# A change to a kernel

A Trainium2 kernel in raw Bass. Each change is traced through the code before it is run; then its result is given, and at the end why.

## The inputs

From the reference program:

~~~python
D_MODEL = 1024
BATCH = 1
SEQ = 256
DEPTH = 2
N_MEM = 256
BRANCH_WIDTH = 512
N_BRANCH = 3
MLA_HEADS = 8
MLA_NOPE = 64
MLA_ROPE = 32
MLA_QK = MLA_NOPE + MLA_ROPE
MLA_V = BRANCH_WIDTH // MLA_HEADS
Q_RANK = 384
KV_RANK = 256
ROPE_THETA = 10000.0
Q_BLOCK = 128
SG_CHUNK = 128
SG_GROUPS = 4
SG_WIDTH = BRANCH_WIDTH
X_HEADS = 4
X_HEAD_DIM = BRANCH_WIDTH // X_HEADS
D_FF = 2688
N_EXPERTS = 8
TOP_K = 2
D_FF_EXPERT = 3584
N_DENSE = (DEPTH + 1) // 2
N_MOE = DEPTH // 2
EPS = 1e-6
P_DQ = Q_RANK
P_DKV = KV_RANK
P_KR = MLA_ROPE
P_SG = 2 * SG_WIDTH
P_XQ = X_HEADS * X_HEAD_DIM
P_GATE = N_BRANCH * D_MODEL
P_TOTAL = P_DQ + P_DKV + P_KR + P_SG + P_XQ + P_GATE
SPLITS = [P_DQ, P_DQ + P_DKV, P_DQ + P_DKV + P_KR, P_DQ + P_DKV + P_KR + P_SG,
          P_DQ + P_DKV + P_KR + P_SG + P_XQ]
kernel_name = 'hybrid_mla_sgmlp_mem_moe_encoder'
~~~

The reference program's inputs, by name, type and shape:

~~~text
x: float32 [1, 256, 1024]
mem: float32 [1, 256, 1024]
positions: int32 [1, 256]
g_mix: float32 [2, 1024]
w_in: float32 [2, 1024, 5280]
g_q: float32 [2, 384]
g_kv: float32 [2, 256]
w_uq: float32 [2, 384, 768]
w_uk: float32 [2, 256, 512]
w_uv: float32 [2, 256, 512]
g_sg: float32 [2, 512]
w_s: float32 [2, 4, 128, 128]
b_s: float32 [2, 4, 128]
g_mem: float32 [1024]
w_mkv: float32 [2, 1024, 1024]
w_br: float32 [2, 3, 512, 1024]
b_gate: float32 [2, 3, 1024]
w_out: float32 [2, 1024, 1024]
g_ffn: float32 [2, 1024]
dense_w1: float32 [1, 1024, 2688]
dense_w3: float32 [1, 1024, 2688]
dense_w2: float32 [1, 2688, 1024]
w_router: float32 [1, 1024, 8]
moe_w1: float32 [1, 8, 1024, 3584]
moe_w3: float32 [1, 8, 1024, 3584]
moe_w2: float32 [1, 8, 3584, 1024]
g_final: float32 [1024]
~~~

## The kernel

This version passes the check below. Parts that the changes do not touch are left out, as marked.

~~~python
from contextlib import ExitStack
import numpy as np
import concourse.bass as bass
from concourse import mybir
F32 = mybir.dt.float32
F32R = mybir.dt.float32r
I32 = mybir.dt.int32
U32 = mybir.dt.uint32
ALU = mybir.AluOpType
ACT = mybir.ActivationFunctionType
# ... lines 11 to 19 stand in the diff
TWO_PI = 6.283185307179586
class Group:
    def __init__(self, bank, use, per=0):
        self.bank, self.use, self.per = bank, use, per
def plan_psum(depth, heads, x_heads, fcd, nblk):
    groups, used, turn = {}, [0] * 8, [0]
    def take(name, bank=None, among=(0, 1, 2, 3, 6, 7)):
        if bank is None:
            bank = among[turn[0] % len(among)]
            turn[0] += 1
        used[bank] += 1
# ... lines 31 to 37 stand in the diff
        for t in range(2):
            take(("mv", l, t))
        for n in range(4):
            take(("nT", 3 * l + 1, n))
        for name in ("cq", "ckv", "sv", "su", "qx"):
            for t in range(2):
                take((name, l, t))
# ... lines 45 to 60 left out
        for d in range(8):
            take(("unit", l, 0, d))
        for n in range(2):
            for t in range(2):
                take(("out", l, t, n))
        for n in range(4):
            take(("nT", 3 * l + 2, n))
# ... lines 68 to 73 stand in the diff
            turn[0] = 0
        else:
            take(("logits", l), bank=6)
            take(("rank", l), bank=7)
            take(("gather0", l, 0), bank=7)
            take(("gather0", l, 1), bank=6)
# ... lines 80 to 119 left out
def build(nc, x, mem, positions, g_mix, w_in, g_q, g_kv, w_uq, w_uk, w_uv, g_sg, w_s, b_s, g_mem,
          w_mkv, w_br, b_gate, w_out, g_ffn, dense_w1, dense_w3, dense_w2, w_router, moe_w1, moe_w3,
          moe_w2, g_final, out):
    DEPTH, D, PT = w_in.shape
    SEQ = x.shape[1]
    QR, KVR = g_q.shape[1], g_kv.shape[1]
    SG = g_sg.shape[1]
    G = w_s.shape[1]
    NBR, BW = w_br.shape[1], w_br.shape[2]
    NOPE, ROPE, H, XH = 64, 32, 8, 4
    QK = NOPE + ROPE
    FD, FE, NE = dense_w1.shape[2], moe_w1.shape[3], moe_w1.shape[1]
    T, KD = SEQ // P, D // P
    KB = BW // P
    FCD, FCM = FD // P, FE // P
    BD, BM = 2, 4
    ND, NM = -(-FCD // BD), FCM // BM
# ... lines 137 to 144 left out
    groups = plan_psum(DEPTH, H, XH, FCD, NM)
    with ExitStack() as ctx:
        def sb(name, shape, dt=F32):
            return ctx.enter_context(nc.sbuf_tensor(name, shape, dt))
        def sem(name):
            return ctx.enter_context(nc.semaphore(name))
        banks = [ctx.enter_context(nc.psum_tensor(f"bank{i}", [P, HALF], F32)) for i in range(8)]
# ... lines 152 to 156 left out
        x_sb = sb("x_sb", [P, T, D])
        hn = sb("hn", [P, T, D])
        hT = [sb(f"hT_{i}", [P, KD, SEQ], F32R) for i in ("hi", "lo")]
        mT = [sb(f"mT_{i}", [P, KD, SEQ], F32R) for i in ("hi", "lo")]
# ... lines 161 to 167 left out
        pbuf = sb("pbuf", [P, T * D])
        ident = sb("ident", [P, P])
# ... lines 170 to 173 left out
        n_vec = 2 * DEPTH * KD + KD + DEPTH * (3 + 2 + G) + DEPTH * NBR * KD
        cols = sb("cols", [P, n_vec])
        half_gate = sb("half_gate", [P, DEPTH * NBR * KD])
        inv_freq = sb("inv_freq", [P, ROPE // 2])
        pos_i = sb("pos_i", [P, T], I32)
# ... lines 179 to 187 stand in the diff
        rrec = sb("rrec", [P, 2, T])
        asum = sb("asum", [P, T, H])
        arec = sb("arec", [P, T, H])
        wrt = sb("wrt", [P, KD, NE])
# ... lines 192 to 203 left out
        scratch = raw[:, MIX_RAW:, :].rearrange("p n c -> p (n c)")
        q_sb = scratch[:, 0:T * H * QK].rearrange("p (t h d) -> p t h d", t=T, h=H)
        k_sb = scratch[:, 1536:1536 + T * H * QK].rearrange("p (t h d) -> p t h d", t=T, h=H)
        v_sb = scratch[:, 3072:3072 + T * BW].rearrange("p (t c) -> p t c", t=T)
        qT = scratch[:, 4096:4096 + H * SEQ].rearrange("p (h s) -> p h s", h=H)
        kT = scratch[:, 6144:6144 + H * SEQ].rearrange("p (h s) -> p h s", h=H)
        prob = pbuf[:, 0:2 * T * SEQ].rearrange("p (n t s) -> p n t s", n=2, t=T)
        probT = pbuf[:, 2 * T * SEQ:].rearrange("p (n t s) -> p n t s", n=2, t=T)
# ... lines 212 to 218 stand in the diff
        sv = sgv[:, :].rearrange("p (t c) -> p t c", t=T)
        bs_row = hn[:, 0, 0:G * P]
        ws_raw = hn[:, 1, 0:G * P].rearrange("p (g j) -> p g j", g=G)
        wsT = hn[:, 1, G * P:].rearrange("p (g j) -> p g j", g=G)
# ... lines 223 to 238 left out
        at, c_of = 0, {}
# ... lines 240 to 244 left out
        x_in = sem("x_in")
        mem_in = sem("mem_in")
# ... lines 247 to 252 left out
        raw_in = [sem(f"raw_in{i}") for i in range(RAW)]
        hi_ready = sem("hi_ready")
        lo_ready = sem("lo_ready")
# ... lines 256 to 260 left out
        squares = sem("squares")
        hn_ready = sem("hn_ready")
# ... lines 263 to 265 left out
        lat_inv = sem("lat_inv")
# ... lines 267 to 273 left out
        merged = sem("merged")
# ... lines 275 to 282 left out
        y_final = sem("y_final")
        def rows(w, c0, c1, r0=0, r1=None):
# ... lines 285 to 312 stand in the diff
                    mixer_piece(("gate", l, n, f), rows(wi, c0, c0 + W))
                    if f % 2 == 0:
                        mixer_piece(("br", l, n, f // 2), rows(w_br[l, n], f * W, (f + 2) * W))
# ... lines 316 to 322 stand in the diff
                    if b < ND:
                        z = min((b + 1) * BD * P, FD)
                        for name, w in (("w1", dense_w1), ("w3", dense_w3)):
                            piece((name, l, b), RAW, rows(w[j], b * BD * P, z))
                    if b:
                        piece(("w2", l, b - 1), RAW,
                              rows(dense_w2[j], 0, D, (b - 1) * BD * P, min(b * BD * P, FD)))
# ... lines 330 to 340 left out
        def raw_wait(eng, n):
            s = pieces[n][1]
            eng.wait_ge(raw_in[s], 16 * sum(len(p[2]) for p in pieces[:n + 1] if p[1] == s))
# ... lines 344 to 349 left out
        def full(eng, name, j=0):
            reached(eng, name, j)
            return banks[groups[name].bank]
        def read(eng, name, j=0):
            g = groups[name]
            eng.wait_ge(bank_free[g.bank], g.use + g.per * j)
        def free(ins, name):
# ... lines 357 to 367 stand in the diff
            for m, n in enumerate(split_order):
                key, slot = pieces[n][:2]
                old = [("piece",) + pieces[split_order[m - SPLIT]][0]] if m >= SPLIT else []
                for q in range(n - 1, -1, -1):
                    if pieces[q][1] == slot:
                        if pieces[q][3] is None:
                            old.append(pieces[q][0])
                        break
                if slot >= MIX_RAW:
                    old.append(("o", key[1], T - 1))
                if any(marks[o][0] >= limit for o in old):
                    return m
            return len(split_order)
        def job_room(name, after=0):
# ... lines 382 to 406 left out
        def _(pe):
            count, recording = 0, True
            def mark(ins, *names):
                nonlocal count
                count += 1
                ins.then_inc(products, 1)
                if recording:
                    for name in names:
                        marks[name] = [count, 0]
            def claim(name, j=0):
                g = groups[name]
                if g.use > 1:
                    pe.wait_ge(bank_free[g.bank], g.use - 1 + g.per * j)
                return banks[g.bank]
            def acc(bank, lhs, rhs, n):
# ... lines 422 to 429 stand in the diff
                return ins
            def weight(key, k):
                n = nth_piece[key]
                m = pieces[n][3]
                pe.wait_ge(lo_ready, m + 1)
# ... lines 435 to 440 left out
            def tok(t):
                return slice(t * P, (t + 1) * P)
            pe.wait_ge(consts, 1)
            pe.wait_ge(vecs_in, 16 * 7)
            b = claim("vecs")
            mark(nc.tensor.transpose(b[:, 0:n_vec], vec_rows, ident[0:n_vec, 0:n_vec]), "vecs")
            def transpose_rows(name, src, n):
                b = claim(name)
                for c in range(min(2, src.shape[2] // P - 2 * n)):
                    for t in range(T):
                        a = c * SEQ + t * P
# ... lines 452 to 462 stand in the diff
                        width = w[0].shape[2]
                        for t in range(T):
                            if k == 0:
# ... lines 466 to 495 stand in the diff
                transposed("qx", hT)
                pe.wait_ge(ws_in, 16 * (l + 1))
                b = claim(("wsT", l))
                for g in range(G):
                    ins = nc.tensor.transpose(b[:, tok(g)], ws_raw[:, g, :], ident[:, :])
                mark(ins, ("wsT", l))
# ... lines 502 to 546 left out
                for step in steps:
# ... lines 548 to 582 left out
                    elif kind in ("qT", "kT"):
# ... lines 584 to 586 left out
                        src = q_sb if kind == "qT" else k_sb
# ... lines 588 to 602 left out
                    else:
                        read(pe, ("apT", l, h))
                        w = BW // H
                        for t in range(T):
# ... lines 607 to 610 left out
                            ins = acc(banks[4 + t][:, h * w:(h + 1) * w], lambda k: probT[:, nth % 2, k, tok(t)],
                                      lambda k: v_sb[:, k, h * w:(h + 1) * w], T)
                            if h == H - 1:
                                mark(ins, ("o", l, t))
                for t in range(T):
                    read(pe, ("o", l, t))
                for n in range(2):
# ... lines 618 to 626 stand in the diff
                            if k == 0:
                                claim(name)
                            ins = acc3(banks[groups[name].bank][:, :], lambda a, q: mT[a][:, q, tok(t)],
                                       lambda a, q: w[a][:, q - 4 * k, :], range(4 * k, 4 * k + 4), k == 0, k == 1)
                            if k:
                                mark(ins, name, *([("piece", "out", l, n, k)] if t else []))
# ... lines 633 to 649 stand in the diff
                                       lambda a, k: hT[a][:, k, :], range(KD), True, True)
                            mark(ins, name, *([("piece", "w3", l, b_)] if cc == last else []))
                    def down(b_):
                        m = min(BD, FCD - b_ * BD)
                        w2 = weight(("w2", l, b_), m)
                        read(pe, ("up", l, b_ * BD + m - 1))
# ... lines 656 to 667 left out
                    for b_ in range(ND + 1):
                        if b_ < ND:
                            up(b_)
                        if b_:
                            down(b_ - 1)
            l = DEPTH - 1
            pe.wait_ge(router_in, 16)
# ... lines 675 to 680 stand in the diff
            mark(ins, ("logits", l))
            pe.wait_ge(consts, N_CONST)
            pe.wait_ge(mask_ready, 1)
            b = claim(("rank", l))
# ... lines 685 to 698 left out
            def job(j):
                def e_weight(kind, b_, half):
                    i = e_at[kind, b_, half]
                    pe.wait_ge(lo_ready, E0 + i + 1 + PER_E * j)
                    return [w[:, (E0 + i) % SPLIT, :].rearrange("p (k c) -> p k c", k=2 if kind == "w2" else 4)
                            for w in (whi, wlo)]
                def up(kind, name, b_):
# ... lines 706 to 768 left out
                    job(j)
# ... lines 770 to 784 stand in the diff
                    dst = raw[:, slot, offset:offset + chunks * width].rearrange("p (k c) -> p k c", k=chunks)
                    sp.dma_start(dst, src).then_inc(raw_in[slot], 16)
                    offset += chunks * width
                last_in[slot] = n
            def job_loads(j, e, first_job):
# ... lines 790 to 799 stand in the diff
                        r0 = (b * BM + half * BM // 2) * P
                        src = moe_w2[0, e, r0:r0 + BM // 2 * P, :]
                    else:
                        src = (moe_w1 if kind == "w1" else moe_w3)[0, e, half * D // 2:(half + 1) * D // 2,
                                                                  b * BM * P:(b + 1) * BM * P]
                    src = src.rearrange("(k p) c -> p k c", p=P)
                    dst = raw[:, slot, :].rearrange("p (k c) -> p k c", k=src.shape[1])
                    sp.dma_start(dst, src).then_inc(raw_in[slot], 16)
# ... lines 808 to 811 left out
            sp.dma_start(gf_row, g_final.partition_broadcast(P)).then_inc(gf_in, 16)
            sp.wait_ge(flag_ready, 1)
            overflow = sp.value_load(more[0:1, 0:1], min_val=0, max_val=1)
            with sp.If(overflow > 0):
                with sp.Fori(0, JOBS - NE) as e:
                    job_loads(e + NE, e, False)
            for t in range(T):
                sp.wait_ge(y_final, t + 1)
                sp.dma_start(out[0, t * P:(t + 1) * P, :], hn[:, t, :]).then_inc(stored, 16)
            sp.wait_ge(stored, 16 * T)
        @block.scalar
# ... lines 823 to 830 stand in the diff
                              v.rearrange("l (k p) -> (l k) p", p=P)).then_inc(vecs_in, 16)
            act.dma_start(vec_rows[c_of["gate"]:n_vec, :],
# ... lines 833 to 838 left out
            def hi_parts(m_end):
                nonlocal n_hi
                for m in range(n_hi, m_end):
                    n = split_order[m]
                    raw_wait(act, n)
                    if m >= SPLIT:
                        reached(act, ("piece",) + pieces[split_order[m - SPLIT]][0])
                    nc.scalar.activation(whi[:, m % SPLIT, 0:floats(n)], raw[:, pieces[n][1], 0:floats(n)],
                                         ACT.Copy).then_inc(hi_ready, 1)
                n_hi = max(n_hi, m_end)
# ... lines 849 to 863 stand in the diff
                    for c in range(2):
                        k = 2 * n + c
                        ins = nc.scalar.activation(dst[0][:, k, :], b[:, c * SEQ:(c + 1) * SEQ], ACT.Copy,
                                                   scale=cols[:, gain + k:gain + k + 1])
# ... lines 868 to 886 stand in the diff
                    nc.scalar.activation(cos_t[:, :, :], ang[:, 3, :, :], ACT.Sin).then_inc(trig, 1)
                for n in range(2):
                    hi_parts(room(("mk", l, n)))
                    b = full(act, ("mk", l, n))
                    free(nc.scalar.activation(mkT[:, 2 * n:2 * n + 2, :].rearrange("p h s -> p (h s)"), b[:, :],
                                              ACT.Copy), ("mk", l, n))
                hi_parts(room(("mv", l, 1), 1))
# ... lines 894 to 924 left out
                act.wait_ge(lat_inv, l + 1)
# ... lines 926 to 947 left out
                for step in steps:
# ... lines 949 to 969 left out
                    elif kind == "mo":
                        b = full(act, name)
                        nc.scalar.activation(yT[0][:, 1, step[1], :], b[:, 0:SEQ], ACT.Copy).then_inc(y_hi, 1)
# ... lines 973 to 979 left out
                for n in range(2):
                    hi_parts(room(("oT", l, n)))
                    b = full(act, ("oT", l, n))
                    nc.scalar.activation(yT[0][:, 0, 2 * n:2 * n + 2, :].rearrange("p h s -> p (h s)"), b[:, :],
                                         ACT.Copy).then_inc(y_hi, 1)
# ... lines 985 to 1005 stand in the diff
            def rows_T(name, n, j):
# ... lines 1007 to 1013 left out
            def expert(j):
                n_hi = 0
                def hi_parts(i_end):
                    nonlocal n_hi
                    for i in range(n_hi, i_end):
                        act.wait_ge(raw_in[i % RAW], 16 * (PER_E // RAW) * j + (e_base[i % RAW] + 16 * (i // RAW + 1)))
                        reached(act, ("e_piece",) + e_pieces[i - SPLIT], j if i >= SPLIT else j - 1)
                        nc.scalar.activation(whi[:, (E0 + i) % SPLIT, :], raw[:, i % RAW, :],
                                             ACT.Copy).then_inc(hi_ready, 1)
                    n_hi = max(n_hi, i_end)
# ... lines 1024 to 1048 left out
                free(nc.scalar.activation(y_sb[:, 0:HALF], b[:, :], ACT.Copy), ("ey", 0))
# ... lines 1050 to 1053 left out
            with act.If(overflow > 0):
                with act.Fori(NE, JOBS) as j:
# ... lines 1056 to 1062 stand in the diff
            def link(ins):
                nonlocal n_step
                n_step += 1
# ... lines 1066 to 1081 stand in the diff
                for m in range(n_lo, m_end):
                    n = split_order[m]
                    size = floats(n)
                    dve.wait_ge(hi_ready, m + 1)
# ... lines 1086 to 1097 stand in the diff
                    dve.wait_ge(hT_hi, 4 * i + n + 1)
                    for c in range(2):
                        k = 2 * n + c
                        ins = V.scalar_tensor_tensor(out=dst[1][:, k, :], in0=b[:, c * SEQ:(c + 1) * SEQ],
                                                     scalar=cols[:, gain + k:gain + k + 1],
                                                     in1=dst[0][:, k, :].bitcast(F32), op0=ALU.mult, op1=ALU.subtract)
                    free(ins, ("nT", i, n))
            b = full(dve, "vecs")
# ... lines 1106 to 1114 stand in the diff
            for t in range(T):
                link(V.tensor_scalar(ang[:, 0, t, :], inv_freq[:, :], pos_f[:, t:t + 1], None, ALU.mult))
# ... lines 1117 to 1120 left out
            for out_, shift in ((2, 0.0), (3, 0.25)):
# ... lines 1122 to 1127 left out
                for c in (C2, C3):
                    link(V.scalar_tensor_tensor(out=r, in0=k, scalar=-c, in1=r, op0=ALU.mult, op1=ALU.add))
                link(V.tensor_scalar(r, r, shift * TWO_PI, None, ALU.add))
                ins = V.tensor_scalar(r, r, 3.14159250, -3.14159250, ALU.min, ALU.max)
                if out_ == 2:
                    link(ins)
            ins.then_inc(angles, 1)
# ... lines 1135 to 1154 stand in the diff
                    free(V.tensor_copy(mv[:, t, :], b[:, :]), ("mv", l, t))
                lo_parts(room(("mv", l, 1), 1))
                norm_lo(3 * l + 1, hT, c_of["mix"] + l * KD)
                for name in ("cq", "ckv"):
                    lo_parts(room((name, l, 1)))
# ... lines 1160 to 1170 stand in the diff
                for n in range(2):
                    lo_parts(room(("su", l, n)))
                for n in range(2):
                    lo_parts(room(("qx", l, n)))
# ... lines 1175 to 1226 left out
                def unit_merge(n, d):
# ... lines 1228 to 1233 left out
                    first = n == 1
# ... lines 1235 to 1240 left out
                    if n == 0:
                        link(V.tensor_copy(mT[0][:, d, :], mixT[:, d, :]))
                        V.tensor_tensor(mT[1][:, d, :], mixT[:, d, :], mT[0][:, d, :].bitcast(F32),
                                        ALU.subtract).then_inc(merged, 1)
                for step in steps:
# ... lines 1246 to 1249 left out
                    if kind in ("ms", "as"):
# ... lines 1251 to 1255 left out
                        V.tensor_scalar(nmax[:, nth % 2, :], rmax[:, nth % 2, :], -(XS if kind == "ms" else QS), None,
                                        ALU.mult).then_inc(max_ready, 1)
# ... lines 1258 to 1297 left out
                for n in range(2):
                    lo_parts(room(("oT", l, n)))
# ... lines 1300 to 1303 left out
                for d in range(KD):
                    lo_parts(room(("unit", l, 0, d)))
# ... lines 1306 to 1321 stand in the diff
                        g = g32_d[:, c % 2, :]
                        part = [v[:, c // BD % 2, c % BD, :] for v in gated_d]
                        link(V.tensor_tensor(g, silu_d[:, c % 4, :], b[:, SEQ:2 * SEQ], ALU.mult))
                        link(V.tensor_copy(part[0], g))
                        free(V.tensor_tensor(part[1], g, part[0].bitcast(F32), ALU.subtract), ("up", l, c))
            l = DEPTH - 1
# ... lines 1328 to 1340 left out
            V.tensor_tensor(mask[:, :, :], hot[:, 0, :, :], hot[:, 1, :, :], ALU.add).then_inc(mask_ready, 1)
# ... lines 1342 to 1382 left out
            def expert(j):
                n_lo = 0
                def lo_parts(i_end):
                    nonlocal n_lo
                    for i in range(n_lo, i_end):
                        s = (E0 + i) % SPLIT
                        dve.wait_ge(hi_ready, PER_E * j + (E0 + i + 1))
                        V.tensor_tensor(wlo[:, s, :], raw[:, i % RAW, :], whi[:, s, :].bitcast(F32),
                                        ALU.subtract).then_inc(lo_ready, 1)
                    n_lo = max(n_lo, i_end)
# ... lines 1393 to 1419 left out
                for n in range(2):
                    for t in range(T):
# ... lines 1422 to 1425 left out
                        free(V.scalar_tensor_tensor(out=xs, in0=b[:, :], scalar=cur[:, 1, t:t + 1], in1=xs,
                                                    op0=ALU.mult, op1=ALU.add), name)
            with dve.Fori(0, NE) as j:
                expert(j)
            dve.wait_ge(flag_ready, 1)
            overflow = dve.value_load(more[0:1, 0:1], min_val=0, max_val=1)
# ... lines 1432 to 1441 stand in the diff
        'b_s', 'g_mem', 'w_mkv', 'w_br', 'b_gate', 'w_out', 'g_ffn', 'dense_w1', 'dense_w3', 'dense_w2',
        'w_router', 'moe_w1', 'moe_w3', 'moe_w2', 'g_final']
def kernel(**inputs):
# ... lines 1445 to 1448 left out
    for name in _INS:
        a = np.ascontiguousarray(inputs[name])
        arrays[f"in_{name}"] = a
        args.append(nc.dram_tensor(f"in_{name}", a.shape, mybir.dt.from_np(a.dtype), kind="ExternalInput").ap())
    args.append(nc.dram_tensor("out", inputs["x"].shape, F32, kind="ExternalOutput").ap())
    build(nc, *args)
    return run_bass_kernel_spmd(nc, [arrays], core_ids=[0]).results[0]["out"]
~~~

## The check

Each version is built for the chip and then run in the instruction-level simulator with its race detector on. The run must end, and the outputs must be finite and agree with the reference within bounds. A version can fail by a data race, a semaphore race, a deadlock, NaN or inf, wrong values, a read of memory that it has not written, or a refusal by the build. The simulator fills memory that was never written with NaN and refuses most reads of bytes that still belong to an earlier tile.

## Change 1, to the kernel above

~~~diff
--- before.py
+++ after.py
@@ -11,9 +11,10 @@
 AX_X = mybir.AxisListType.X
 P = 128
 CAP = 128
-RAW = 6
-MIX_RAW = 2
+RAW = 7
+MIX_RAW = 3
 SPLIT = 3
+MEM_AT = 6
 SLOT = 2048
 HALF = 512
 EPS = 1e-6
@@ -31,7 +32,7 @@
         groups[name] = Group(bank, used[bank])
     take("vecs")
     for l in range(depth):
-        for n in range(4):
+        for n in range(4 if l == 0 else 0):
             take(("nT", 3 * l, n))
         for n in range(2):
             take(("mk", l, n))
@@ -68,6 +69,8 @@
         turn[0] = 0
         if l % 2 == 0:
             for c in range(fcd):
+                for n in range(4 if c == MEM_AT else 0):
+                    take(("nT", 3 * l + 3, n), among=(0, 1, 2, 3))
                 take(("up", l, c), among=(0, 1, 2, 3))
             for n in range(4):
                 take(("y", l, n), bank=4 + n)
@@ -179,9 +182,9 @@
         pos_f = sb("pos_f", [P, T])
         cos_t = sb("cos_t", [P, T, ROPE // 2])
         sin_t = sb("sin_t", [P, T, ROPE // 2])
-        sumsq = sb("sumsq", [P, 8])
-        rin = sb("rin", [P, 8])
-        nr = sb("nr", [P, 3, 8])
+        sumsq = sb("sumsq", [P, 12])
+        rin = sb("rin", [P, 10])
+        nr = sb("nr", [P, 2, 10])
         rmax = sb("rmax", [P, 2, T])
         nmax = sb("nmax", [P, 2, T])
         rsum = sb("rsum", [P, 2, T])
@@ -212,7 +215,6 @@
         junk, pT_flat = pbuf[:, 0:2 * HALF], pbuf[:, 2 * HALF:]
         uT = junk.rearrange("p (g s) -> p g s", g=G)
         mixed = pT_flat.rearrange("p (t c) -> p t c", t=T)
-        mem_sb = pbuf[:, :].rearrange("p (t c) -> p t c", t=T)
         mixT = hn[:, :, :].rearrange("p t c -> p (t c)").rearrange("p (k s) -> p k s", k=KD)
         o_sb = cqkv[:, :, :].rearrange("p t c -> p (t c)")[:, 0:T * BW].rearrange(
             "p (t c) -> p t c", t=T)
@@ -285,28 +287,34 @@
             r1 = w.shape[0] if r1 is None else r1
             return w[r0:r1, c0:c1].rearrange("(k p) c -> p k c", p=P)
         pieces, nth_piece = [], {}
-        def piece(key, slots, *parts, split=True):
+        turn = 0
+        def piece(key, slots, *parts, split=True, slot=None):
+            nonlocal turn
             n_split = sum(1 for p in pieces if p[3] is not None)
+            if slot is None:
+                slot = turn % slots
+                turn += 1
             nth_piece[key] = len(pieces)
-            pieces.append((key, (len(pieces) - first) % slots, parts, n_split if split else None))
+            pieces.append((key, slot, parts, n_split if split else None))
         for l in range(DEPTH):
-            first = len(pieces)
+            turn = 0
             wi, hk = w_in[l], D // 2
-            def mixer_piece(key, *parts, split=True):
-                piece(key, MIX_RAW, *parts, split=split)
+            def mixer_piece(key, *parts, **how):
+                piece(key, MIX_RAW, *parts, **how)
             for n in range(2):
                 mixer_piece(("mk", l, n), rows(w_mkv[l], n * W, (n + 1) * W))
             for k in range(2):
                 mixer_piece(("mv", l, k), rows(w_mkv[l], BW, 2 * BW, k * hk, (k + 1) * hk))
+            half_q = H * QK // 2
+            mixer_piece(("uq", l, 0), rows(w_uq[l], 0, half_q), split=False, slot=RAW - 2)
+            mixer_piece(("ukv", l), rows(w_uk[l], 0, H * NOPE), rows(w_uv[l], 0, BW), split=False, slot=RAW - 1)
             for name, c0, c1 in (("cq", 0, C_KV), ("ckv", C_KV, C_SG), ("sv", C_SG + SG, C_XQ)):
                 for k in range(2):
                     mixer_piece((name, l, k), rows(wi, c0, c1, k * hk, (k + 1) * hk))
             for name, c0 in (("su", C_SG), ("qx", C_XQ)):
                 for n in range(2):
                     mixer_piece((name, l, n), rows(wi, c0 + n * W, c0 + (n + 1) * W))
-            for n in range(2):
-                mixer_piece(("uq", l, n), rows(w_uq[l], n * H * QK // 2, (n + 1) * H * QK // 2), split=False)
-            mixer_piece(("ukv", l), rows(w_uk[l], 0, H * NOPE), rows(w_uv[l], 0, BW), split=False)
+            mixer_piece(("uq", l, 1), rows(w_uq[l], half_q, 2 * half_q), split=False)
             for n in (1, 2, 0):
                 for f in range(4):
                     c0 = C_GATE + n * D + f * W
@@ -316,7 +324,7 @@
             for n in range(2):
                 for k in range(2):
                     mixer_piece(("out", l, n, k), rows(w_out[l], n * HALF, (n + 1) * HALF, k * hk, (k + 1) * hk))
-            first = len(pieces)
+            turn = 0
             if l % 2 == 0:
                 j = l // 2
                 for b in range(ND + 1):
@@ -357,11 +365,11 @@
             ins.then_inc(bank_free[groups[name].bank], 1)
         unit_names = [("unit", l) + s[1:] for l in range(DEPTH)
                       for s in [s for s in steps if s[0] == "unit"] + [("unit", 0, d) for d in range(KD)]]
-        N_SQ, n = [], 0
+        N_SQ, n = [T], T
         for l in range(DEPTH):
-            N_SQ += [n + T, n + 2 * T, n + 6 * T]
-            n += 6 * T
-        N_SQ.append(n + T)
+            N_SQ += [n + 2 * T, n + 7 * T, None]
+            n += 7 * T
+        N_SQ[-1] = n + 2 * T
         split_order = [n for n, p in enumerate(pieces) if p[3] is not None]
         def room(name, after=0):
             limit = marks[name][0] + after
@@ -422,8 +430,10 @@
                 for k in range(n):
                     ins = nc.tensor.matmul(bank, lhs(k), rhs(k), start=(k == 0), stop=(k == n - 1))
                 return ins
-            def acc3(bank, lhs, rhs, chunks, start, stop):
+            def acc3(bank, lhs, rhs, chunks, start, stop, norm=None):
                 for k in chunks:
+                    if norm is not None and k % 2 == 0:
+                        read(pe, ("nT", norm, k // 2))
                     for a, b in ((0, 0), (0, 1), (1, 0)):
                         ins = nc.tensor.matmul(bank, lhs(a, k), rhs(b, k), start=(start and k == chunks[0] and a + b == 0),
                                                stop=(stop and k == chunks[-1] and a == 1))
@@ -452,11 +462,18 @@
                         ins = nc.tensor.transpose(b[:, a:a + P], src[:, t, tok(2 * n + c)], ident[:, :])
                 mark(ins, name)
             def transpose_norm(i):
-                pe.wait_ge(hn_ready, T * (i + 1))
-                for n in range(4):
-                    transpose_rows(("nT", i, n), hn, n)
+                for t in range(T):
+                    pe.wait_ge(hn_ready, T * i + t + 1)
+                    for n in range(4):
+                        name = ("nT", i, n)
+                        b = banks[groups[name].bank] if t else claim(name)
+                        for c in range(2):
+                            a = c * SEQ + t * P
+                            ins = nc.tensor.transpose(b[:, a:a + P], hn[:, t, tok(2 * n + c)], ident[:, :])
+                        if t == T - 1:
+                            mark(ins, name)
             for l in range(DEPTH):
-                def token_major(name, src):
+                def token_major(name, src, norm=None):
                     bs = None
                     for k in range(2):
                         w = weight((name, l, k), KD // 2)
@@ -466,30 +483,28 @@
                                 claim((name, l, t))
                             ins = acc3(banks[groups[name, l, t].bank][:, 0:width],
                                        lambda a, q: src[a][:, q, tok(t)], lambda a, q: w[a][:, q - 4 * k, :],
-                                       range(4 * k, 4 * k + 4), k == 0, k == 1)
+                                       range(4 * k, 4 * k + 4), k == 0, k == 1, None if t else norm)
                             if k == 1 and t == 0:
                                 mark(ins, (name, l, 0))
                         if k == 0:
                             mark(ins, ("piece", name, l, 0))
                         else:
                             mark(ins, (name, l, 1), ("piece", name, l, 1))
-                def transposed(name, src):
+                def transposed(name, src, norm=None):
                     for n in range(2):
                         w = weight((name, l, n), KD)
                         b = claim((name, l, n))
                         for c in range(2):
                             ins = acc3(b[:, c * SEQ:(c + 1) * SEQ], lambda a, k: w[a][:, k, tok(c)],
-                                       lambda a, k: src[a][:, k, :], range(KD), True, True)
+                                       lambda a, k: src[a][:, k, :], range(KD), True, True,
+                                       None if n or c else norm)
                         mark(ins, (name, l, n), ("piece", name, l, n))
-                transpose_norm(3 * l)
-                for n in range(4):
-                    read(pe, ("nT", 3 * l, n))
-                transposed("mk", mT)
+                if l == 0:
+                    transpose_norm(0)
+                transposed("mk", mT, 3 * l)
                 token_major("mv", mT)
                 transpose_norm(3 * l + 1)
-                for n in range(4):
-                    read(pe, ("nT", 3 * l + 1, n))
-                token_major("cq", hT)
+                token_major("cq", hT, 3 * l + 1)
                 token_major("ckv", hT)
                 token_major("sv", hT)
                 transposed("su", hT)
@@ -618,9 +633,10 @@
                     transpose_rows(("oT", l, n), o_sb, n)
                 for d in range(KD):
                     unit(0, d)
-                pe.wait_ge(merged, KD * (l + 1))
                 for n in range(2):
                     for k in range(2):
+                        if n == 0:
+                            pe.wait_ge(merged, KD * l + KD // 2 * (k + 1))
                         w = weight(("out", l, n, k), KD // 2)
                         for t in range(T):
                             name = ("out", l, t, n)
@@ -633,17 +649,17 @@
                         if k == 0:
                             mark(ins, ("piece", "out", l, n, k))
                 transpose_norm(3 * l + 2)
-                for n in range(4):
-                    read(pe, ("nT", 3 * l + 2, n))
                 if l % 2 == 0:
                     def up(b_):
                         w1, w3 = weight(("w1", l, b_), KD), weight(("w3", l, b_), KD)
                         last = min(BD, FCD - b_ * BD) - 1
                         for cc in range(last + 1):
                             name = ("up", l, b_ * BD + cc)
+                            if name[2] == MEM_AT:
+                                transpose_norm(3 * l + 3)
                             b = claim(name)
                             ins = acc3(b[:, 0:SEQ], lambda a, k: w1[a][:, k, tok(cc)], lambda a, k: hT[a][:, k, :],
-                                       range(KD), True, True)
+                                       range(KD), True, True, None if b_ or cc else 3 * l + 2)
                             if cc == last:
                                 mark(ins, ("piece", "w1", l, b_))
                             ins = acc3(b[:, SEQ:2 * SEQ], lambda a, k: w3[a][:, k, tok(cc)],
@@ -675,6 +691,8 @@
             b = claim(("logits", l))
             for t in range(T):
                 for k in range(KD):
+                    if t == 0 and k % 2 == 0:
+                        read(pe, ("nT", 3 * l + 2, k // 2))
                     for a in range(2):
                         ins = nc.tensor.matmul(b[:, t * NE:(t + 1) * NE], hT[a][:, k, tok(t)].bitcast(F32), wrt[:, k, :],
                                                start=(k + a == 0), stop=(k == KD - 1 and a == 1))
@@ -770,15 +788,20 @@
         @block.sync
         def _(sp):
             last_in = {}
-            for n, (key, slot, parts, n_split) in enumerate(pieces):
+            def wait_slot(slot, scratch):
                 if slot in last_in:
                     old = pieces[last_in[slot]]
                     if old[3] is None:
                         reached(sp, old[0])
                     else:
                         sp.wait_ge(lo_ready, old[3] + 1)
-                if slot >= MIX_RAW:
-                    read(sp, ("o", key[1], T - 1))
+                if scratch is not None:
+                    read(sp, ("o", scratch, T - 1))
+            sp.dma_start(hn[:, :, :], mem[0].rearrange("(t p) c -> p t c", p=P)).then_inc(mem_in, 16)
+            for n, (key, slot, parts, n_split) in enumerate(pieces):
+                if n == MIX_RAW:
+                    sp.dma_start(x_sb[:, :, :], x[0].rearrange("(t p) c -> p t c", p=P)).then_inc(x_in, 16)
+                wait_slot(slot, key[1] if slot >= MIX_RAW and n_split is not None else None)
                 offset = 0
                 for src in parts:
                     chunks, width = src.shape[1], src.shape[2]
@@ -790,10 +813,7 @@
                 for i, (kind, b, half) in enumerate(e_pieces):
                     slot = i % RAW
                     if first_job and i < RAW:
-                        old = pieces[last_in[slot]]
-                        sp.wait_ge(lo_ready, old[3] + 1)
-                        if slot >= MIX_RAW:
-                            read(sp, ("o", DEPTH - 1, T - 1))
+                        wait_slot(slot, DEPTH - 1 if slot >= MIX_RAW else None)
                     else:
                         sp.wait_ge(lo_ready, E0 + i - RAW + 1 + PER_E * j)
                     if kind == "w2":
@@ -823,8 +843,6 @@
         def _(act):
             act.dma_start(vec_rows[c_of["mem"]:c_of["mem"] + KD, :],
                           g_mem.rearrange("(k p) -> k p", p=P)).then_inc(vecs_in, 16)
-            act.dma_start(mem_sb, mem[0].rearrange("(t p) c -> p t c", p=P)).then_inc(mem_in, 16)
-            act.dma_start(x_sb[:, :, :], x[0].rearrange("(t p) c -> p t c", p=P)).then_inc(x_in, 16)
             for name, v in (("mix", g_mix), ("ffn", g_ffn), ("q", g_q), ("kv", g_kv), ("sg", g_sg)):
                 n = v.shape[0] * v.shape[1] // P
                 act.dma_start(vec_rows[c_of[name]:c_of[name] + n, :],
@@ -849,15 +867,14 @@
             def own_squares():
                 if n_sq:
                     act.wait_ge(squares, n_sq)
-            def square(src, width, col, products_to=junk):
+            def square(src, width, col):
                 nonlocal n_sq
                 own_squares()
-                nc.scalar.activation(products_to[:, 0:width], src, ACT.Square,
+                nc.scalar.activation(junk[:, 0:width], src, ACT.Square,
                                      accum_out=sumsq[:, col:col + 1]).then_inc(squares, 1)
                 n_sq += 1
-            def norm_stats(src, products_to=junk):
-                for t in range(T):
-                    square(src[:, t, :], D, 6 + t, products_to)
+            def half_square(t, n):
+                square(x_sb[:, t, n * HALF:(n + 1) * HALF], HALF, 6 + 2 * t + n)
             def norm_hi(i, dst, gain):
                 for n in range(4):
                     b = full(act, ("nT", i, n))
@@ -868,19 +885,20 @@
                     ins.then_inc(hT_hi, 1)
             n_unit = 0
             for l in range(DEPTH):
-                act.wait_ge(mem_in, 16 * (l + 1))
-                norm_stats(mem_sb, hn[:, 0, :])
                 if l == 0:
+                    act.wait_ge(mem_in, 16)
+                    for t in range(T):
+                        square(hn[:, t, :], D, 10 + t)
                     read(act, "vecs")
+                    hi_parts(2)
+                    norm_hi(0, mT, c_of["mem"])
                     hi_parts(SPLIT)
                     act.wait_ge(x_in, 16)
-                else:
-                    hi_parts(room(("y", l - 1, 3), 1))
-                    for n in range(4):
-                        read(act, ("y", l - 1, n))
-                act.wait_ge(hn_ready, T * (3 * l + 1))
-                norm_stats(x_sb)
-                norm_hi(3 * l, mT, c_of["mem"])
+                for n in range(2):
+                    for t in range(T):
+                        if l:
+                            read(act, ("y", l - 1, 2 * t + n))
+                        half_square(t, n)
                 if l == 0:
                     act.wait_ge(angles, 1)
                     nc.scalar.activation(sin_t[:, :, :], ang[:, 2, :, :], ACT.Sin).then_inc(trig, 1)
@@ -985,21 +1003,25 @@
                 for d in range(KD):
                     hi_parts(room(("unit", l, 0, d)))
                     unit_tanh(0, d)
+                own_squares()
                 for n in range(2):
                     for t in range(T):
-                        hi_parts(room(("out", l, t, n)))
+                        if n * t == 0:
+                            hi_parts(room(("out", l, t, n)))
                         read(act, ("out", l, t, n))
-                norm_stats(x_sb)
+                        half_square(t, n)
                 hi_parts(room(("out", l, 1, 1), 1))
                 norm_hi(3 * l + 2, hT, c_of["ffn"] + l * KD)
                 own_squares()
                 if l % 2 == 0:
+                    act.dma_start(hn[:, :, :], mem[0].rearrange("(t p) c -> p t c", p=P)).then_inc(mem_in, 16)
                     for c in range(FCD):
+                        if c == MEM_AT:
+                            norm_hi(3 * l + 3, mT, c_of["mem"])
                         hi_parts(room(("up", l, c)))
                         b = full(act, ("up", l, c))
                         nc.scalar.activation(silu_d[:, c % 4, :], b[:, 0:SEQ], ACT.Silu).then_inc(silu_ready, 1)
-                    read(act, ("up", l, FCD - 1))
-                    act.dma_start(mem_sb, mem[0].rearrange("(t p) c -> p t c", p=P)).then_inc(mem_in, 16)
+                    hi_parts(room(("y", l, 3), 1))
             act.wait_ge(gap_ready, 1)
             nc.scalar.activation(gap[:, 1, :], gap[:, 0, :], ACT.Exp).then_inc(gap_exp, 1)
             gain = c_of["ffn"] + (DEPTH - 1) * KD
@@ -1056,7 +1078,7 @@
                     expert(j)
             for n in range(4):
                 read(act, ("scatter", n), overflow * (JOBS - NE) + (NE - 1))
-            norm_stats(x_sb)
+                half_square(n % 2, n // 2)
         @block.vector
         def _(dve):
             n_step = 0
@@ -1066,16 +1088,21 @@
                 ins.then_inc(dve_step, 1)
                 dve.wait_ge(dve_step, n_step)
             V = nc.vector
-            def inv_sqrt(a, z, widths):
+            def inv_sqrt(a, z):
                 v, w, y = nr[:, 0, a:z], nr[:, 1, a:z], rin[:, a:z]
-                for i, width in enumerate(widths):
-                    link(V.tensor_scalar(nr[:, 0, a + 2 * i:a + 2 * i + 2], sumsq[:, a + 2 * i:a + 2 * i + 2],
-                                         1.0 / width, EPS, ALU.mult, ALU.add))
                 link(V.tensor_scalar(y.bitcast(I32), v.bitcast(I32), -0.5, 1597463007.0, ALU.mult, ALU.add))
-                for i in range(4):
+                for i in range(3):
                     link(V.scalar_tensor_tensor(out=w, in0=y, scalar=-0.5, in1=y, op0=ALU.mult, op1=ALU.mult))
                     link(V.tensor_tensor(w, w, v, ALU.mult))
                     link(V.scalar_tensor_tensor(out=y, in0=w, scalar=1.5, in1=y, op0=ALU.add, op1=ALU.mult))
+            def means(a, z, src, width):
+                link(V.tensor_scalar(nr[:, 0, a:z], src, 1.0 / width, EPS, ALU.mult, ALU.add))
+            def row_scale(i, t):
+                dve.wait_ge(squares, N_SQ[i] - (T - 1 - t))
+                a = 6 + 2 * t
+                link(V.tensor_tensor(nr[:, 0, 6 + t:7 + t], sumsq[:, a:a + 1], sumsq[:, a + 1:a + 2], ALU.add))
+                means(6 + t, 7 + t, nr[:, 0, 6 + t:7 + t], D)
+                inv_sqrt(6 + t, 7 + t)
             n_lo = 0
             def lo_parts(m_end):
                 nonlocal n_lo
@@ -1086,12 +1113,12 @@
                     V.tensor_tensor(wlo[:, m % SPLIT, 0:size], raw[:, pieces[n][1], 0:size],
                                     whi[:, m % SPLIT, 0:size].bitcast(F32), ALU.subtract).then_inc(lo_ready, 1)
                 n_lo = max(n_lo, m_end)
-            def normalise(i, src):
-                dve.wait_ge(squares, N_SQ[i])
-                inv_sqrt(6, 8, [D])
-                for t in range(T):
-                    V.tensor_scalar(hn[:, t, :], src[:, t, :], rin[:, 6 + t:7 + t], None,
-                                    ALU.mult).then_inc(hn_ready, 1)
+            def normalise(i, t):
+                row_scale(i, t)
+                V.tensor_scalar(hn[:, t, :], x_sb[:, t, :], rin[:, 6 + t:7 + t], None, ALU.mult).then_inc(hn_ready, 1)
+            def normalise_memory():
+                for t in range(T):
+                    V.tensor_scalar(hn[:, t, :], hn[:, t, :], rin[:, 8 + t:9 + t], None, ALU.mult).then_inc(hn_ready, 1)
             def norm_lo(i, dst, gain):
                 for n in range(4):
                     b = full(dve, ("nT", i, n))
@@ -1106,9 +1133,13 @@
             V.tensor_copy(cols[:, :], b[:, 0:n_vec])
             free(V.tensor_scalar(half_gate[:, :], b[:, c_of["gate"]:n_vec], 0.5, None, ALU.mult), "vecs")
             read(dve, "vecs")
-            normalise(0, mem_sb)
+            dve.wait_ge(squares, N_SQ[0])
+            means(8, 10, sumsq[:, 10:12], D)
+            inv_sqrt(8, 10)
+            normalise_memory()
+            lo_parts(2)
+            norm_lo(0, mT, c_of["mem"])
             lo_parts(SPLIT)
-            norm_lo(0, mT, c_of["mem"])
             dve.wait_ge(pos_in, 16)
             dve.wait_ge(pool_step, 3 + ROPE // 2)
             link(V.tensor_copy(pos_f[:, :], pos_i[:, :]))
@@ -1135,20 +1166,18 @@
             units = 0
             for l in range(DEPTH):
                 if l:
-                    lo_parts(room(("y", l - 1, 3)))
-                    normalise(3 * l, mem_sb)
-                    for t in range(T):
-                        for n in range(2):
+                    for n in range(2):
+                        for t in range(T):
                             b = full(dve, ("y", l - 1, 2 * t + n))
                             xs = x_sb[:, t, n * HALF:(n + 1) * HALF]
                             free(V.tensor_tensor(xs, xs, b[:, :], ALU.add), ("y", l - 1, 2 * t + n))
-                    norm_lo(3 * l, mT, c_of["mem"])
-                    lo_parts(room(("y", l - 1, 3), 1))
+                lo_parts(room(("mk", l, 0)))
                 dve.wait_ge(x_in, 16)
                 reached(dve, ("nT", 3 * l, 3))
+                for t in range(T):
+                    normalise(3 * l + 1, t)
                 for n in range(2):
                     lo_parts(room(("mk", l, n)))
-                normalise(3 * l + 1, x_sb)
                 for t in range(T):
                     lo_parts(room(("mv", l, t)))
                     b = full(dve, ("mv", l, t))
@@ -1160,11 +1189,14 @@
                 for t in range(T):
                     read(dve, ("ckv", l, t))
                     read(dve, ("cq", l, t))
-                inv_sqrt(0, 4, [QR, KVR])
-                V.tensor_copy(nr[:, 2, 0:4], rin[:, 0:4]).then_inc(lat_inv, 1)
+                means(0, 2, sumsq[:, 0:2], QR)
+                means(2, 4, sumsq[:, 2:4], KVR)
+                inv_sqrt(0, 4)
+                V.tensor_copy(nr[:, 0, 0:4], rin[:, 0:4]).then_inc(lat_inv, 1)
                 lo_parts(room(("sv", l, 1), 1))
                 dve.wait_ge(squares, N_SQ[3 * l + 1] + 3 * T)
-                inv_sqrt(4, 6, [SG])
+                means(4, 6, sumsq[:, 4:6], SG)
+                inv_sqrt(4, 6)
                 for t in range(T):
                     V.tensor_scalar(sv[:, t, :], sv[:, t, :], rin[:, 4 + t:5 + t], None,
                                     ALU.mult).then_inc(vn_ready, 1)
@@ -1306,16 +1338,23 @@
                     unit_merge(0, d)
                 for n in range(2):
                     for t in range(T):
-                        lo_parts(room(("out", l, t, n)))
+                        if n * t == 0:
+                            lo_parts(room(("out", l, t, n)))
                         b = full(dve, ("out", l, t, n))
                         xs = x_sb[:, t, n * HALF:(n + 1) * HALF]
                         free(V.scalar_tensor_tensor(out=xs, in0=b[:, :], scalar=0.5, in1=xs, op0=ALU.mult,
                                                     op1=ALU.add), ("out", l, t, n))
-                normalise(3 * l + 2, x_sb)
+                        if n:
+                            normalise(3 * l + 2, t)
                 lo_parts(room(("out", l, 1, 1), 1))
                 norm_lo(3 * l + 2, hT, c_of["ffn"] + l * KD)
                 if l % 2 == 0:
                     for c in range(FCD):
+                        if c == MEM_AT - 2:
+                            dve.wait_ge(mem_in, 32)
+                            normalise_memory()
+                        if c == MEM_AT:
+                            norm_lo(3 * l + 3, mT, c_of["mem"])
                         lo_parts(room(("up", l, c)))
                         dve.wait_ge(silu_ready, c + 1)
                         b = banks[groups["up", l, c].bank]
@@ -1432,10 +1471,9 @@
             with dve.If(overflow > 0):
                 with dve.Fori(NE, JOBS) as j:
                     expert(j)
-            dve.wait_ge(squares, N_SQ[-1])
             dve.wait_ge(gf_in, 16)
-            inv_sqrt(6, 8, [D])
             for t in range(T):
+                row_scale(-1, t)
                 V.scalar_tensor_tensor(out=hn[:, t, :], in0=x_sb[:, t, :], scalar=rin[:, 6 + t:7 + t], in1=gf_row,
                                        op0=ALU.mult, op1=ALU.mult).then_inc(y_final, 1)
 _INS = ['x', 'mem', 'positions', 'g_mix', 'w_in', 'g_q', 'g_kv', 'w_uq', 'w_uk', 'w_uv', 'g_sg', 'w_s',
~~~

### Trace

**Step 1. The diff, hunk by hunk.**
- Constants: `RAW` becomes 7, `MIX_RAW` 3, and `MEM_AT = 6` is new. `raw` grows by one 2048-float slot; `scratch` stays four slots.
- PSUM plan: layer 1's memory transposes `("nT", 3, n)` move into layer 0's dense loop, before `("up", 0, 6)`, in banks 0 to 3.
- `sumsq`, `rin` and `nr` are resized; `mem_sb` is gone and memory loads into `hn`.
- Pieces: explicit `slot`; uq 0 and ukv go to slots 5 and 6, and uq 1 stays in the ring.
- `N_SQ` is recounted for half-row squares.
- PE: per-row `transpose_norm`, waits on `nT` moved into `acc3`, `merged` split in two, and `transpose_norm(3 * l + 3)` inside `up`.
- SP: `wait_slot`, first `mem` load and `x` load.
- ACT: half squares, second `mem` load, `norm_hi(3 * l + 3)` at `c == MEM_AT`.
- DVE: `row_scale`, `normalise(i, t)`, `normalise_memory`, `norm_lo(3 * l + 3)` at `c == MEM_AT`, three Newton rounds.

**Step 2. Slots.** E_pieces per job: 7 blocks of 6 give `PER_E` = 42, and 42 // 7 = 6 exactly, so the `raw_in` count per job holds; 42 is also a multiple of `SPLIT`. uq 0 is 3 × 384 = 1152 floats and ukv is 2048, so both fit a slot. Slots 5 and 6 are the bytes of `qT` and `kT`. Their writers follow PE transposes; whether all projections precede those is in left-out lines. The next dense load into slot 5 meets both `reached(sp, old[0])` and `read(sp, ("o", scratch, T - 1))`, which closes the load side. The SBUF total cannot be formed from the printed lines.

**Step 3. Counts of squares.** `N_SQ` starts `[2]` with n = 2. Layer 0 gives 6, 16, None; layer 1 gives 20, 30, None; the last becomes 34. ACT issues 2 memory squares, 4 half squares (6), 6 latent ones (12), 4 halves (16), then 20, 26, 30, 34. These agree. For t = 0 the wait is one less: the halves run (t0,n0), (t1,n0), (t0,n1), (t1,n1), so after three of them row 0 is complete. `rin` columns 8 and 9 are written once and not touched by `row_scale`, so memory's scale survives for layer 1.

**Step 4. `hn` ownership.** The first `mem` load precedes `act.wait_ge(mem_in, 16)`; DVE scales in place only after `squares` reaches 2. The second load is issued after `norm_hi(3 * l + 2, ...)`, whose `full` waits on all four `nT` groups, so PE has finished reading `hn`. DVE waits `mem_in` 32. `hn_ready` runs 2, 4, 6, 8 through norms 0 to 3, matching `T * i + t + 1`. No race appears there.

**Step 5. The out loop.** Does dropping `hi_parts` at (n=1, t=1) starve PE? Output (t=1, n=1) uses the same two pieces as (t=0, n=1), which are covered by the room taken at t = 0. DVE's `normalise(2, 0)` waits for ACT's square of (t0, n1), which needs only DVE's earlier adds. This advances. Then `hi_parts(room(("out", l, 1, 1), 1))` comes ahead of `norm_hi`; the `after` of 1 lets through pieces freed by that very product.

**Step 6. The dense loop up to c = 5.** Split pieces of layer 0's FFN, numbered from its first: 0 w1 b0, 1 w3 b0, 2 w1 b1, 3 w3 b1, 4 w2 b0, 5 w1 b2, 6 w3 b2, 7 w2 b1, 8 w1 b3, 9 w3 b3, 10 w2 b2. With `SPLIT` = 3, piece 8 needs piece 5 released and piece 9 needs piece 6 released.

PE runs up(0), up(1), down(0), up(2), down(1), up(3). Piece 5 is released by the `("piece", "w1", l, 2)` mark, made just before the w3 product of c = 5. Piece 6 is released by `mark(ins, name, *([("piece", "w3", l, b_)] if cc == last else []))`, the same instruction that marks `("up", 0, 5)`. Both names get one count; call it K.

ACT at c = 5 executes `hi_parts(room(("up", l, c)))`. `room` has limit K with `after` 0 and stops at the first m with `marks[o][0] >= limit`. Piece 9 has old mark K, so it is excluded. ACT has made parts at most through piece 8. DVE's `lo_parts` has the same bound.

**Step 7. c = 6.** Who makes the parts of piece 9? On ACT the next lines are `if c == MEM_AT: norm_hi(3 * l + 3, mT, c_of["mem"])`, and only after that `hi_parts(room(("up", l, c)))`. `norm_hi` begins with `b = full(act, ("nT", i, n))`, which waits for a PE product of `("nT", 3, 0)`; its body holds no `hi_parts`.

On PE, up(3) is b_ = 3, cc = 0, c = 6. Its first line is `w1, w3 = weight(("w1", l, b_), KD), weight(("w3", l, b_), KD)`, evaluated before the loop over cc. `weight` does `pe.wait_ge(lo_ready, m + 1)`, and for w3 b3 this is piece 9. The `transpose_norm(3 * l + 3)` that produces `nT` comes afterwards.

So PE waits for `lo_ready` of piece 9. That needs DVE's `lo_parts`, which waits `hi_ready` from ACT. ACT stands in `norm_hi` waiting for PE's transposes. DVE itself stands in `norm_lo(3 * l + 3, ...)` on the same `full`, likewise ahead of its `lo_parts`.

**Step 8. Is there another way out?** down(1) lies between, using piece 7, whose predecessor piece 4 was released in down(0), so PE passes it and reaches up(3). No other engine makes split parts: `hi_ready` and `lo_ready` for pieces come from `hi_parts` and `lo_parts` only. A semaphore wait on an engine's own stream holds everything behind it, and the PE wait stands before the transposes in issue order. The earlier norms do not have this shape: norm 0 transposes ahead of any `weight`, while norms 1 and 2 have `hi_parts(room(..., 1))` first. With FCD = 21, c = 6 does occur.

**Step 9. Remaining places.** The tail's half squares follow one `scatter` read each; the index order is in left-out lines, but DVE's adds are issued n-major, and either numbering leaves each half already added. It is not reached anyway. Three Newton rounds from the bit-trick seed are accurate enough for fp32.

**Step 10. Weighing.** Nothing certain precedes layer 0's FFN. At its seventh column the three engines form a closed cycle on every schedule: PE on `lo_ready`, ACT and DVE on `("nT", 3, 0)`. The forecast is a deadlock there; a space refusal from the extra slot remains possible but unsupported.

Verdict before the run: it deadlocks (chance of passing: 4 in 100).

### Result

The version deadlocked.

~~~text
DeadlockException: Deadlock detected!
simulate(): machine quiescent with 13 timeline(s) still parked — deadlock:
  Core 0: DVE waits for PE, PE waits for DVE.
  The program has branches, so an instruction said to be still to come may never run.
  Core 0: DVE is stuck at I-10235 (EventSemaphore, just before kernel.py:1128): products (Sem100) is 138 and must be >= 139. PE I-2395 (Matmult, kernel.py:472) would add 1, but comes 10 instructions after I-2381, where PE is stuck; 278 more instructions would add to it.
  Core 0: PE is stuck at I-2381 (EventSemaphore, just before kernel.py:472): lo_ready (Sem126) is 45 and must be >= 46. DVE I-10251
~~~

## Trying a fix

Step 7 found this. PE's missing `lo_ready` 46 is split piece 45: 36 mixer pieces, then dense piece 9, w3 of block 3. DVE's missing product 139 is the memory transpose awaited in `norm_lo`. The cut message omits ACT. Transposing before `weight` breaks the cycle at its source.

~~~diff
--- before.py
+++ after.py
@@ -652,10 +652,10 @@
                 if l % 2 == 0:
                     def up(b_):
+                        if b_ * BD == MEM_AT:
+                            transpose_norm(3 * l + 3)
                         w1, w3 = weight(("w1", l, b_), KD), weight(("w3", l, b_), KD)
                         last = min(BD, FCD - b_ * BD) - 1
                         for cc in range(last + 1):
                             name = ("up", l, b_ * BD + cc)
-                            if name[2] == MEM_AT:
-                                transpose_norm(3 * l + 3)
                             b = claim(name)
                             ins = acc3(b[:, 0:SEQ], lambda a, k: w1[a][:, k, tok(cc)], lambda a, k: hT[a][:, k, :],
~~~

The transposes need only `hn_ready` and banks freed by columns 2 to 5, none of which needs piece 9. ACT and DVE then finish the norm and reach `room(("up", l, 6))`, which admits it. Product order, marks and bank uses are unchanged, since only waits move. `MEM_AT` 6 starts block 3. Layer 1 and the expert tail have not yet run with this change; their printed counts agree, so the remaining risk lies mostly in left-out lines. Chance of passing: 85 in 100.

The patched version passed the check.

The run confirms the cure: with the transposes issued ahead of `weight`, the wait cycle is gone, and layer 1 and the expert tail pass as well; the patched version was not run on a chip. Only PE's waits move, so the memory prefetch stays. Given up is any `MEM_AT` that does not start a block: `b_ * BD == MEM_AT` would skip the transposes.

## Why change 1 failed

The rule comes from the code: a part must be made before its makers wait for any product issued behind its `weight`. Before the change this held, because the memory transposes stood ahead of the layer's own `weight` calls and outside the dense loop, where `hi_parts` and `lo_parts` precede each wait for a column. A chip would hang too, since these are semaphore waits that nothing else meets.

The trace in hindsight. Steps 6 and 7 decided it, and both hold.

The printed part of the message names PE and DVE; ACT's place in `norm_hi` rests on the code.

Step 2 left open the SBUF total and the order of projections against `qT` and `kT`; Step 9 left the scatter order and asserted three Newton rounds without a bound. This build fitted, and the patched version, which moves only PE's waits, passes, so those doubts are settled for this check, not for a chip. No second fault showed.

To carry over. When a product is moved behind a wait for weight parts, check that the engines making those parts do so before they wait for that product, or issue the product ahead of the wait. In a loop, check also what limit their look-ahead had at the previous trip.
